# A change to a kernel

A Trainium2 kernel in raw Bass. Each change is traced through the code before it is run; then its result is given, and at the end why.

## The inputs

From the reference program:

~~~python
D_MODEL = 1024
BATCH = 1
SEQ = 512
DEPTH = 1
HEAD_DIM = 64
A_HEADS = 4
IDX_HEADS = 8
IDX_DIM = 32
DSA_TOPK_MAX = 256
B_HEADS = 4
B_KV_HEADS = 2
WINDOW = 128
C_HEADS = 4
MOBA_BLOCK = 256
MOBA_TOPK = 3
MOBA_Q_CHUNK = 64
D_HEADS = 4
Q_BLOCK = 128
N_BRANCH = 4
BRANCH_WIDTH = 4 * HEAD_DIM
PEER_HEADS = 8
N_KEYS = 128
N_EXPERTS = N_KEYS * N_KEYS
PEER_QDIM = 128
PEER_TOPK = 16
PEER_CHUNK = 128
LN_EPS = 1e-5
NEG_INF = -1e30
DEEPNORM_ALPHA = (2 * DEPTH) ** 0.25
DEEPNORM_BETA = (8 * DEPTH) ** -0.25
IN_WIDTHS = (
    A_HEADS * HEAD_DIM, HEAD_DIM, HEAD_DIM,
    IDX_HEADS * IDX_DIM, IDX_DIM, IDX_HEADS,
    B_HEADS * HEAD_DIM, B_KV_HEADS * HEAD_DIM, B_KV_HEADS * HEAD_DIM,
    C_HEADS * HEAD_DIM, C_HEADS * HEAD_DIM, C_HEADS * HEAD_DIM,
    D_HEADS * HEAD_DIM, D_HEADS * HEAD_DIM, D_HEADS * HEAD_DIM,
    N_BRANCH * D_MODEL,
)
IN_COLS = sum(IN_WIDTHS)
V_COLUMN_GROUPS = (2, 8, 11, 14)
kernel_name = 'hybrid_dsa_swa_moba_stickbreak_peer'
def setup_inputs(seed: int = 0) -> dict:
    key = jax.random.key(seed)
    ks = jax.random.split(key, 13)
    nrm = lambda k, shape: jax.random.normal(k, shape, jnp.float32)
    x = nrm(ks[0], (BATCH, SEQ, D_MODEL))
    bounds = np.concatenate([[0], np.cumsum(IN_WIDTHS)])
    col_scale = np.ones((IN_COLS,), np.float32)
    for gi in V_COLUMN_GROUPS:
        col_scale[bounds[gi]:bounds[gi + 1]] = DEEPNORM_BETA
    w_in = nrm(ks[1], (DEPTH, D_MODEL, IN_COLS)) * (D_MODEL ** -0.5) * jnp.asarray(col_scale)
    w_branch = nrm(ks[2], (DEPTH, N_BRANCH, BRANCH_WIDTH, D_MODEL)) * (BRANCH_WIDTH ** -0.5 * DEEPNORM_BETA)
    w_out = nrm(ks[3], (DEPTH, D_MODEL, D_MODEL)) * (D_MODEL ** -0.5 * DEEPNORM_BETA)
    attn_sinks = 0.5 * nrm(ks[4], (DEPTH, B_HEADS))
    ln1_g = 1.0 + 0.02 * nrm(ks[5], (DEPTH, D_MODEL))
    ln1_b = 0.02 * nrm(ks[6], (DEPTH, D_MODEL))
    peer_wq = nrm(ks[7], (DEPTH, D_MODEL, PEER_HEADS * PEER_QDIM)) * (D_MODEL ** -0.5)
    peer_subkeys = nrm(ks[8], (DEPTH, PEER_HEADS, 2, N_KEYS, PEER_QDIM // 2)) * ((PEER_QDIM // 2) ** -0.5)
    peer_u = nrm(ks[9], (DEPTH, N_EXPERTS, D_MODEL)) * (D_MODEL ** -0.5 * DEEPNORM_BETA)
    peer_v = nrm(ks[10], (DEPTH, N_EXPERTS, D_MODEL)) * ((PEER_HEADS * PEER_TOPK) ** -0.5 * DEEPNORM_BETA)
    ln2_g = 1.0 + 0.02 * nrm(ks[11], (DEPTH, D_MODEL))
    ln2_b = 0.02 * nrm(ks[12], (DEPTH, D_MODEL))
    return {'x': x, 'w_in': w_in, 'w_branch': w_branch, 'w_out': w_out, 'attn_sinks': attn_sinks,
            'ln1_g': ln1_g, 'ln1_b': ln1_b, 'peer_wq': peer_wq, 'peer_subkeys': peer_subkeys,
            'peer_u': peer_u, 'peer_v': peer_v, 'ln2_g': ln2_g, 'ln2_b': ln2_b}
def setup_inputs(seed=0):
    import zlib
    import numpy as np
    out = dict(_drawn_inputs(seed))
    spreads = {}
    factors = {'attn_sinks': 8.0,
     'ln1_g': 2.697,
     'ln1_b': 2.731,
     'peer_wq': 4.89,
     'peer_subkeys': 4.872,
     'peer_u': 5.183,
     'peer_v': 4.875,
     'ln2_g': 2.827,
     'ln2_b': 2.887}
    for name, (base, spread) in spreads.items():
        noise = np.random.default_rng([zlib.crc32(name.encode()), seed]).standard_normal(out[name].shape)
        drawn = base * np.exp(spread * noise) if base else spread * noise
        out[name] = jnp.asarray(drawn.astype(out[name].dtype))
    for name, factor in factors.items():
        out[name] = (out[name] * factor).astype(out[name].dtype)
    return out
~~~

## The kernel

This version passes the check below. Parts that the changes do not touch are left out, as marked.

~~~python
import concourse.bass as bass
from concourse import mybir
F32 = mybir.dt.float32
F32R = mybir.dt.float32r
U32 = mybir.dt.uint32
F16 = mybir.dt.float16
ALU = mybir.AluOpType
ACT = mybir.ActivationFunctionType
P = 128
S = 512
NT = S // P
DM = 1024
KC = DM // P
HD = 64
SCALE = HD ** -0.5
NH = 4
IH, ID = 8, 32
IDX_SCALE = (IH * ID) ** -0.5
TOPK = 128
EH, EK = 8, 16
NK = 128
ALPHA = 2.0 ** 0.25
EPS = 1e-5
BIG = 1.0e30
UNSEEN = -2.0e38
TAKEN = -3.0e38
SLOPES = [2.0 ** (-8.0 * i / 12) for i in range(1, 13)]
N_IDX = 3
N_FIRST = N_IDX + 6
N_FILL = 29
N_ATT = N_FIRST + N_FILL
N_MERGE = 24
U_OUT = N_ATT + N_MERGE
U_WQ = U_OUT + KC
U_EXP = U_WQ + KC
U_VAL = U_EXP + P
U_END = U_VAL + P
RAW = 4
HI_AHEAD = 3
WARM = 16
LO_AHEAD = 2
TOK = 32
BANK_EXP = N_ATT + 16
DT = S - P
NB = DT // TOK
N_QUAD = DT // 4
MARKED = 8
N_MARK = DT // MARKED
PIECES = 2
GATE_SCALE = 2.0 ** 15
FIRST_UNITS, ROUTE_UNITS, MARK_UNITS = 16, 14, 16
TAIL = FIRST_UNITS + 3 * (ROUTE_UNITS + MARK_UNITS)
ROUTE_DOTS, MARK_DOTS = (3, 6, 6), 30
U_SLOTS, V_SLOTS = 5, 6
FMA_START, FMA_END = 2, P - 12
KEPT = 8
GATE_GROUP, GELU_GROUP = 16, 4
def routed_at(j):
    return FIRST_UNITS + (j - 1) * (ROUTE_UNITS + MARK_UNITS)
def dots_before(b):
    return sum(ROUTE_DOTS[:b]) + MARK_DOTS * b
def dots_by(k):
    if k < FIRST_UNITS:
        return 0
    b, at = divmod(k - FIRST_UNITS, ROUTE_UNITS + MARK_UNITS)
    if k >= TAIL:
        return min(P, dots_before(3) + (P - dots_before(3)) * (k - TAIL + 1) // (P - TAIL - 4))
    if at < ROUTE_UNITS:
        return dots_before(b) + ROUTE_DOTS[b] * max(0, at - 6) // (ROUTE_UNITS - 7)
    return dots_before(b) + ROUTE_DOTS[b] + MARK_DOTS * (at - ROUTE_UNITS + 1) // MARK_UNITS
HEADS = [("C", h) for h in range(NH)] + [("D", h) for h in range(NH)] + \
        [("B", h) for h in (0, 2, 1, 3)] + [("A", h) for h in range(NH)]
Y_SLOT = {"A": 0, "B": 2, "C": 4, "D": 6}
SET = {"C": 0, "B": 0, "D": 6, "A": 6}
SLOPE = {"A": SLOPES[0::3], "B": SLOPES[1::3], "C": SLOPES[2::3]}
V_CHUNK = {"A": 0, "C": 1, "D": 3, "B": 5}
UNITS = [("proj", s) for s in (6, 7, 9)] + [("proj", s) for s in range(6)] + \
        [("proj", 6 + s) for s in range(6)] + [("gate", g) for g in (0, 1)] + \
        [("proj", s) for s in (0, 1, 2, 4)] + [("gate", g) for g in (2, 3, 4)] + \
        [("proj", s) for s in (6, 7, 8)] + [("gate", g) for g in range(5, 16)]
assert len(UNITS) == N_ATT
V_UNITS = {2: (9, 0), 7: (4, 1), 8: (5, 2), 13: (10, 3), 14: (11, 4), 20: (4, 5)}
QK_DONE = {"C": 7, "D": 13, "B": 20, "A": 27}
MERGE = []
for _c in range(KC):
    if _c >= NH:
        MERGE += [("gate", 4 * _c + _n) for _n in range(4)]
    MERGE.append(("branch", _c))
assert len(MERGE) == N_MERGE
Y_SPLIT = {25: (0, 1), 26: (2,), 27: (3,), 28: (4,), 29: (5,), 30: (6,)}
N_ITEM = 32
CHOICES = [3] * 8 + [1] * 8 + [2] * 8
assert sum(CHOICES) == 3 * TOPK // 8
V_ORDER = sorted(V_UNITS)
def filled_by(s):
    return 4 if s < -1 else KC + (KC * N_FILL - KC) * (s + 1) // N_ITEM
def units_in(s):
    return range(N_FIRST + (filled_by(s - 1) if s >= 0 else 0) // KC, N_FIRST + filled_by(s) // KC)
def kind_of(s):
    return HEADS[2 * (s // 4)][0]
def soft_item(s):
    return s if s < 8 else s - 8
def keys_of(kind, t):
    return (max(t - 1, 0) * P, (1 if t == 0 else 2) * P) if kind == "B" else (0, (t + 1) * P)
def row_at(kind, t):
    return 2 * P * t if kind == "B" else P * t * (t + 1) // 2
def col_at(kt):
    return S * kt - P * kt * (kt - 1) // 2
def peer_block(nc, xT, x_rows, w_units, u_units, v_rows, u_rows, sinks, ln1_g, ln1_b, subk, ln2_g, ln2_b,
               gelu_d, gate_d, out):
    base = 16512
    def at(name, kb, shape, dt=F32):
        return nc.alloc_sbuf_tensor_at(name, shape, dt, offset=base + int(kb * 1024))
    raw = at("raw", 0, [P, RAW, DM])
    w_hi = at("w_hi", 16, [P, RAW, DM], F32R)
# ... lines 116 to 118 left out
    R = 80
    projT = at("projT", R + 0, [P, 12, S])
    v_tok = at("v_tok", R + 24, [P, 6, NT, P])
    gates = at("gates", R + 36, [P, 16, S])
    y = at("y", R + 68, [P, 8, S])
    x_raw = at("x_raw", R + 68, [P, KC, S])
    row = [at(f"row{i}", R + 84 + 4 * i, [P, 2, S]) for i in range(2)]
    ls = [at(f"ls{i}", R + 92 + 4 * i, [P, 2, S]) for i in range(2)]
    bias = ls[0]
    colw = [at(f"colw{i}", R + 100 + 4 * i, [P, 2, S]) for i in range(2)]
    tmp = at("tmp", R + 108, [P, 2, S])
    dist = at("dist", R + 113, [P, S])
    dist_w = at("dist_w", R + 115, [P, 2 * P])
    dist_a = at("dist_a", R + 116, [P, 1280])
    ident = at("ident", R + 121, [P, P])
    neg_after = at("neg_after", R + 121.5, [P, P])
    neg_ones = at("neg_ones", R + 122, [P, P])
    hide = at("hide", R + 123, [P, P])
    unseen = at("unseen", R + 123.5, [P, P])
    iota = at("iota", R + 124, [P, P])
    small = at("small", R + 124.5, [P, 160])
    numbers = at("numbers", R + 125.25, [P, P, MARKED], F16)
    mx, nbias, rsum, esink, rinv = (small[:, 8 * i:8 * i + 8].rearrange("p (a t) -> p a t", a=2) for i in range(5))
    top8 = small[:, 40:48]
    sink_t = small[:, 48:52]
    sink8 = small[:, 52:56]
    stats = small[:, 56:104].rearrange("p (t a s) -> p t a s", t=4, a=2)
    mean_var = small[:, 104:112].rearrange("p (t s) -> p t s", t=4)
    var_eps = small[:, 112:116]
    stdev = small[:, 116:120]
    rstd = small[:, 120:124]
    newton = small[:, 124:128]
    keep_hi = [at(f"keep_hi{i}", R + 52 + 4 * i, [P, 2, S], F32R) for i in range(2)]
    keep_lo = [at(f"keep_lo{i}", R + 60 + 4 * i, [P, 2, S], F32R) for i in range(2)]
    after_r = at("after_r", R + 112, [P, P], F32R)
    ones_r = at("ones_r", R + 112.5, [P, P], F32R)
    y_hi = [at(f"y_hi{g}", R + kb, [P, S], F32R) for g, kb in enumerate((32, 34, 0, 2, 4, 6, 8, 10))]
    y_lo = [at(f"y_lo{g}", R + kb, [P, S], F32R) for g, kb in enumerate((12, 14, 18, 20, 22, 26, 28, 30))]
    x_tok = at("x_tok", R + 68, [P, NT, DM])
    m_hi = at("m_hi", R + 84, [P, KC, S], F32R)
    m_lo = at("m_lo", R + 100, [P, KC, S], F32R)
    prod = [at("prod0", R + 24, [P, S]), at("prod1", R + 16, [P, S]),
            at("prod2", R + 116, [P, S]), at("prod3", R + 118, [P, S])]
    wq_hi = at("wq_hi", R + 36, [P, RAW, DM], F32R)
    wq_lo = at("wq_lo", R + 52, [P, RAW, DM], F32R)
    ln_g = at("ln_g", R + 0, [P, DM])
    ln_b = at("ln_b", R + 4, [P, DM])
    sk_raw = at("sk_raw", R + 8, [P, EH, 2 * NK])
    sk_hi = at("sk_hi", R + 16, [P, EH, 2 * NK], F32R)
    sk_lo = at("sk_lo", R + 24, [P, EH, 2 * NK], F32R)
    q_hi = at("q_hi", R + 84, [P, EH, S], F32R)
    q_lo = at("q_lo", R + 100, [P, EH, S], F32R)
    sub = at("sub", R + 36, [P, NT, 2 * EH * NK])
    cand = at("cand", R + 0, [P, EH, 10, 8])
    s_top = at("s_top", R + 8, [P, EH, 2, EK])
    i_top = at("i_top", R + 9, [P, EH, 2, EK], U32)
    c_top = at("c_top", R + 10, [P, EH, EK])
    c_pos = at("c_pos", R + 10.5, [P, EH, EK], U32)
    c_row = at("c_row", R + 11, [P, EH * EK])
    c_col = at("c_col", R + 11.5, [P, EH * EK])
    c_line, c_low, c_eight = (at(f"c_part{i}", R + 4 + 0.5 * i, [P, EH * EK], U32) for i in range(3))
    c_last, c_second, c_other = (at(f"c_part{i}", R + 4 + 0.5 * i, [P, EH * EK]) for i in range(3, 6))
    pick = at("pick", R + 12, [P, 3, P])
    marks = at("marks", R + 14.5, [P, 4, P], F16)
    g_sum = at("g_sum", R + 15.5, [P, 2, EH])
    match = at("match", R + 28, [P, 2, P, MARKED], F16)
    left = at("left", R + 16, [P, 3, P, MARKED], F16)
    right = [at(f"right{i}", R + kb, [P, 3, P, MARKED], F16) for i, kb in enumerate((22, 2))]
    gelu_t = at("gelu_t", R + 32, [P, 2, DT])
    stage = [at(f"stage{i}", R + 84 + 16 * i, [P, P, TOK]) for i in range(2)]
    eid = at("eid", R + 121.5, [P, P], U32)
    g_own = at("g_own", R + 122, [P, P])
    h_own = at("h_own", R + 122.5, [P, P])
    w_own = at("w_own", R + 123, [P, P])
    u_got = [at(f"u_got{i}", R + kb, [P, DM]) for i, kb in enumerate((36, 40, 116, 44, 48))]
    v_got = [at(f"v_got{i}", R + 84 + 4 * i, [P, DM]) for i in range(V_SLOTS)]
    own = [at(f"own{i}", R + 108 + 4 * i, [P, DM]) for i in range(2)]
    gate_in = [at("gate_in0", R + 0, [P, NB, GATE_GROUP, TOK]), at("gate_in1", 48, [P, NB, GATE_GROUP, TOK])]
    gelu_in = [at(f"gelu_in{i}", R + 56 + 6 * i, [P, GELU_GROUP, DT]) for i in range(2)]
    gh_hi = at("gh_hi", R + 24, [P, 4, DT], F32R)
    gh_lo = at("gh_lo", R + 30, [P, 4, DT], F32R)
    gh = at("gh", R + 52, [P, 2, DT])
    ln2_gt = at("ln2_gt", 72, [P, DM])
    ln2_bt = at("ln2_bt", 76, [P, DM])
    ps = nc.alloc_psum_tensor("ps", [P, 8, S], F32)
    def sem(name):
        return nc.alloc_semaphore(name)
    const_in, kidx_in, xtok_in, ln_in, sk_in, ln2_in, out_done = (sem(n) for n in (
        "const_in", "kidx_in", "xtok_in", "ln_in", "sk_in", "ln2_in", "out_done"))
# ... lines 208 to 229 left out
    route_step, gexp_in, gexp_done, pick_set, pickT_full, pickT_set = (sem(n) for n in (
        "route_step", "gexp_in", "gexp_done", "pick_set", "pickT_full", "pickT_set"))
    match_set, right_set, gate_full, gate_read, marks_step, numbers_set = (sem(n) for n in (
        "match_set", "right_set", "gate_full", "gate_read", "marks_step", "numbers_set"))
    stage_out = [sem(f"stage_out{i}") for i in range(2)]
    eid_set, dot_done, own_gelu, fma_done, own_x = (sem(n) for n in (
# ... lines 236 to 242 left out
    def wait_lo(engine, n):
        if n < U_EXP + LO_AHEAD:
            engine.wait_ge(lo_done, n + 1)
        else:
            first = U_EXP + LO_AHEAD
            if n < first + P:
                engine.wait_ge(lo_pool, n - first + 1)
            else:
                engine.wait_ge(lo_dve, n - first - P + 1)
    def hi_of(n):
        return (wq_hi if U_WQ <= n < U_WQ + RAW else w_hi)[:, n % RAW, :]
    def lo_of(n):
        return (wq_lo if U_WQ <= n < U_WQ + RAW else w_lo)[:, n % RAW, :]
    def pair_slot(p):
        return Y_SLOT[HEADS[2 * p][0]] + p % 2
    def branch_bank(c, n):
        return ps[:, (2 + n if c >= NH else (7, 6, 4, 5)[n] if c % 2 else (2, 3, 0, 1)[n]), :]
    def merged(c):
        return prod[1][:] if c == KC - 1 else branch_bank(c, 3)
    def index_bank(s):
        return ps[:, 2 + s % 4, :]
    with nc.Block() as block:
        @block.sync
        def _(sp):
            def load_unit(n, src):
                if n >= RAW:
                    wait_lo(sp, n - RAW)
                sp.dma_start(raw[:, n % RAW, :], src).then_inc(raw_in[n % RAW], 16)
# ... lines 271 to 273 left out
            for n in range(1, RAW):
                load_unit(n, w_units[n])
            sp.dma_start(sink_t, sinks.to_broadcast([P, NH])).then_inc(const_in, 16)
            for n in range(RAW, U_OUT):
                load_unit(n, w_units[n])
# ... lines 279 to 283 left out
            sp.wait_ge(unit_done, U_OUT)
            sp.dma_start(ln_g[:], ln1_g.to_broadcast([P, DM])).then_inc(ln_in, 16)
            sp.dma_start(ln_b[:], ln1_b.to_broadcast([P, DM])).then_inc(ln_in, 16)
            sp.wait_ge(sk_zero, 1)
            for half in range(2):
# ... lines 289 to 292 left out
            def load_gates(g, part):
# ... lines 294 to 296 left out
                if g == 0:
                    half = GATE_GROUP // 2
                    first = (P - KEPT, 0)[part]
                    sp.dma_start(gate_in[slot][:, :, half * part:half * part + half, :],
                                 gate_d[:, :, first:first + half, :].rearrange("b p j t -> p b j t"))\
                        .then_inc(gate_back[slot], 16)
                else:
                    first = GATE_GROUP * g - KEPT
                    sp.dma_start(gate_in[slot][:, 3 * part:3 * part + 3, :, :],
                                 gate_d[3 * part:3 * part + 3, :, first:first + GATE_GROUP, :]
                                 .rearrange("b p j t -> p b j t")).then_inc(gate_back[slot], 16)
            def load_gelu(m):
                sp.wait_ge(gh_set, GELU_GROUP * (m - 1))
                for s in range(2):
                    sp.wait_ge(gelu_out[s], 16 * (2 * m - 2))
                first = GELU_GROUP * m - KEPT
                sp.dma_start(gelu_in[m % 2][:], gelu_d[:, first:first + GELU_GROUP, :])\
                    .then_inc(gelu_back[m % 2], 16)
            for j in range(P):
# ... lines 316 to 323 left out
            for j in range(P):
                load_unit(U_VAL + j, v_rows[:, (j - KEPT) % P, :])
                if j == 5:
                    sp.wait_ge(unit_done, U_VAL)
                    sp.dma_start(ln2_gt[:], ln2_g.to_broadcast([P, DM])).then_inc(ln2_in, 16)
                    sp.dma_start(ln2_bt[:], ln2_b.to_broadcast([P, DM])).then_inc(ln2_in, 16)
                if j % GELU_GROUP == 0 and j >= 8 and j // GELU_GROUP < P // GELU_GROUP:
                    load_gelu(j // GELU_GROUP)
# ... lines 332 to 344 left out
        def _(pool):
            step = [0]
            def link(ins):
                step[0] += 1
                ins.then_inc(const_step, 1)
                pool.wait_ge(const_step, step[0])
            def select(t, op, fill, base, pattern, mult):
                link(pool.affine_select(out=t, in_=t, compare_op=op, fill=fill, base=base, pattern=pattern,
                                        channel_multiplier=mult))
            def split_lo(n, in_loop=0):
                pool.wait_ge(hi_done, in_loop + n + 1)
                pool.tensor_tensor(lo_of(n), raw[:, n % RAW, :], hi_of(n).bitcast(F32),
                                   ALU.subtract).then_inc(lo_done, 1)
            def times_g(t, g_tile, norm_sem, done):
                pool.wait_ge(norm_sem, t + 1)
                pool.tensor_tensor(x_tok[:, t, :], x_tok[:, t, :], g_tile[:], ALU.mult).then_inc(done, 1)
            exact = dict(allow_small_or_imprecise_dtypes=True)
            link(pool.memset(ident[:], 0.0))
            select(ident[:], ALU.not_equal, 1.0, 0, [[-1, P]], 1)
            split_lo(0)
            link(pool.iota(dist[:], pattern=[[-1, S]], base=S - P, channel_multiplier=1, **exact))
            select(dist[:], ALU.is_ge, BIG, S - P, [[-1, S]], 1)
            link(pool.memset(unseen[:], 0.0))
            select(unseen[:], ALU.is_ge, UNSEEN, 0, [[-1, P]], 1)
            split_lo(1)
            link(pool.iota(dist_w[:], pattern=[[-1, 2 * P]], base=P, channel_multiplier=1, **exact))
            select(dist_w[:], ALU.is_ge, BIG, P, [[-1, 2 * P]], 1)
            select(dist_w[:], ALU.is_gt, BIG, 0, [[1, 2 * P]], -1)
            split_lo(2)
            link(pool.memset(hide[:], 0.0))
            select(hide[:], ALU.is_gt, -BIG, 0, [[1, P]], -1)
            split_lo(3)
            link(pool.memset(neg_after[:], -1.0))
            select(neg_after[:], ALU.is_gt, 0.0, 0, [[-1, P]], 1)
            link(pool.memset(neg_ones[:], -1.0))
            pool.iota(iota[:], pattern=[[1, P]], base=0, channel_multiplier=0, **exact).then_inc(consts, 1)
            pool.iota(numbers[:], pattern=[[1, P], [0, MARKED]], base=0, channel_multiplier=0, **exact)\
                .then_inc(numbers_set, 1)
            for n in range(4, U_EXP + LO_AHEAD):
                if n == U_WQ + RAW:
                    pool.wait_ge(sk_hi_set, 1)
                    pool.tensor_tensor(sk_lo[:], sk_raw[:], sk_hi[:].bitcast(F32), ALU.subtract)\
                        .then_inc(sk_lo_set, 1)
                if n == U_OUT + 4:
                    pool.wait_ge(unit_done, U_OUT)
                    pool.memset(sk_raw[:], 0.0).then_inc(sk_zero, 1)
                split_lo(n)
            def expert_lo(k):
                n = U_EXP + k + LO_AHEAD
                pool.wait_ge(hi_done, n + 1)
                pool.tensor_tensor(w_lo[:, n % RAW, :], raw[:, n % RAW, :], w_hi[:, n % RAW, :].bitcast(F32),
                                   ALU.subtract).then_inc(lo_pool, 1)
            def get_u(e):
                if e >= U_SLOTS:
                    pool.wait_ge(dot_done, e - U_SLOTS + 1)
                elif e == 3:
                    pool.wait_ge(pick_set, 2)
                pool.indirect_dma_start(
                    out=u_got[e % U_SLOTS][:], out_offset=None, in_=u_rows,
                    in_offset=bass.IndirectOffsetOnAxis(ap=eid[:, e:e + 1], axis=0)).then_inc(u_in[e % U_SLOTS], 16)
            def get_v(e):
                if e >= V_SLOTS:
                    pool.wait_ge(fma_done, e - V_SLOTS + 1)
                pool.indirect_dma_start(
                    out=v_got[e % V_SLOTS][:], out_offset=None, in_=v_rows.rearrange("p a d -> (p a) d"),
                    in_offset=bass.IndirectOffsetOnAxis(ap=eid[:, e:e + 1], axis=0)).then_inc(v_in[e % V_SLOTS], 16)
            got = [0]
            def rows_to(n):
                while got[0] < min(n, P):
                    get_u(got[0])
                    got[0] += 1
# ... lines 416 to 433 left out
        def _(act):
            def split_hi(n):
                act.wait_ge(raw_in[n % RAW], 16 * (n // RAW + 1))
                if U_WQ <= n < U_WQ + RAW:
                    act.wait_ge(prod_set, 4 * KC)
                elif U_WQ + RAW <= n < U_EXP:
                    act.wait_ge(unit_done, n - 2 * RAW + 1)
                elif n >= RAW:
                    act.wait_ge(unit_done, n - RAW + 1)
                act.activation(hi_of(n), raw[:, n % RAW, :], ACT.Copy).then_inc(hi_done, 1)
            def projected(n):
                kind, k = UNITS[n]
                act.wait_ge(unit_done, n + 1)
                act.activation(projT[:, k, :] if kind == "proj" else gates[:, k, :], ps[:, n % 2, :], ACT.Copy)\
                    .then_inc(bank_read, 1)
            def v_to_tokens(n):
                act.wait_ge(vt_full, V_ORDER.index(n) + 1)
                act.activation(v_tok[:, V_UNITS[n][1]], ps[:, n % 2, :].rearrange("p (t c) -> p t c", t=NT),
                               ACT.Copy).then_inc(vt_read, 1)
            def relu_scores(first):
                for s in range(first, first + 4):
                    act.wait_ge(score_full, s + 1)
                    if s >= 2:
                        act.wait_ge(idx_added, s - 1)
                    n = (s // IH + 2) * P
                    act.activation(tmp[:, s % 2, :n], index_bank(s)[:, :n], ACT.Relu, scale=IDX_SCALE)\
                        .then_inc(relu_done, 1)
# ... lines 461 to 481 left out
            def keep_high(s):
                n = keys_of("D", s % 4)[1]
                act.wait_ge(softplus_set, s - 8 + 1)
                if s - 8 >= 2:
                    act.wait_ge(t_full, s - 1)
                act.activation(keep_hi[s % 2][:, :, :n], row[s % 2][:, :, :n], ACT.Copy).then_inc(keep_hi_set, 1)
            def weights(s):
                n = keys_of(kind_of(s), s % 4)[1]
                if kind_of(s) != "D":
                    act.wait_ge(t_full, s + 1)
                    if s >= 2:
                        act.wait_ge(pv_done, 2 * (s - 1))
                    act.activation(colw[s % 2][:, :, :n], ps[:, 4:6, :n], ACT.Copy).then_inc(t_read_act, 1)
                else:
                    act.wait_ge(t_read_dve, s - 8 + 1)
                    act.activation(colw[s % 2][:, :, :n], colw[s % 2][:, :, :n], ACT.Exp).then_inc(weight_exp, 1)
            def unit(n):
                if n + HI_AHEAD < U_END:
                    split_hi(n + HI_AHEAD)
                projected(n)
# ... lines 502 to 545 left out
            def merged_high(c):
                act.wait_ge(merge_step, 3 * c + 3)
                act.activation(m_hi[:, c, :], merged(c), ACT.Copy).then_inc(m_hi_set, 1)
            late = 0
            for k, (kind, c) in enumerate(MERGE):
                n = N_ATT + k
                if k > 0:
                    split_hi(n + HI_AHEAD)
                    if MERGE[k - 1][0] == "branch":
                        merged_high(MERGE[k - 1][1])
                if kind == "gate":
                    act.wait_ge(unit_done, n + 1)
                    act.wait_ge(prod_set, 4 * (c // 4 - NH) + 4)
# ... lines 559 to 569 left out
            def root(t, var_sem, std_sem):
                act.wait_ge(var_sem, t + 1)
                act.activation(stdev[:, t:t + 1], var_eps[:, t:t + 1], ACT.Sqrt).then_inc(std_sem, 1)
            def hT_high(t):
                act.wait_ge(hT_full, t + 1)
                act.activation(tok_hi[:, :, t * P:(t + 1) * P],
                               ps[:, 2 * t:2 * t + 2, :].rearrange("p a (c q) -> p (a c) q", c=4), ACT.Copy)\
                    .then_inc(hT_hi, 1)
# ... lines 578 to 601 left out
            def gelu_of(j):
                act.wait_ge(unit_done, U_EXP + j + 1)
                kept = j - (P - KEPT)
                if kept >= 0:
                    to = gelu_in[kept // GELU_GROUP][:, kept % GELU_GROUP, :]
                    act.activation(to, ps[:, j % 2, 0:DT], ACT.Gelu).then_inc(bank_read, 1)
                else:
                    if j >= 2:
                        act.wait_ge(gelu_out[j % 2], 16 * (j // 2))
                    act.activation(gelu_t[:, j % 2, :], ps[:, j % 2, 0:DT], ACT.Gelu).then_inc(bank_read, 1)
                    act.wait_ge(bank_read, BANK_EXP + j + 1)
                    act.dma_start(gelu_d[:, j, :], gelu_t[:, j % 2, :]).then_inc(gelu_out[j % 2], 16)
            def expert_unit(j):
                split_hi(U_EXP + j + HI_AHEAD)
                gelu_of(j)
            def take_gates(q):
                body, quad = q // 8, q % 8
                act.wait_ge(gate_full, q + 1)
                if quad == 0 and body >= 2:
                    act.wait_ge(stage_out[body % 2], 16 * (body // 2))
                act.activation(stage[body % 2][:, :, 4 * quad:4 * quad + 4],
                               ps[:, 2 + q % 3, :].rearrange("p (t j) -> p j t", t=4), ACT.Copy,
                               scale=1.0 / GATE_SCALE).then_inc(gate_read, 1)
                if quad == 7:
                    store_gates(body)
            def store_gates(body):
                act.wait_ge(gate_read, 8 * body + 8)
                act.dma_start(gate_d[body].rearrange("p j t -> p (j t)"),
                              stage[body % 2][:].rearrange("p j t -> p (j t)")).then_inc(stage_out[body % 2], 16)
            def gate_exp(b):
                act.wait_ge(gexp_in, b + 1)
                act.activation(pick[:, 2, :], pick[:, 2, :], ACT.Exp).then_inc(gexp_done, 1)
# ... lines 634 to 651 left out
            def finish_norm(t):
                root(t, var2_set, std2_set)
                act.wait_ge(shift_set, t + 1)
                act.activation(x_tok[:, t, :], x_tok[:, t, :], ACT.Identity, scale=rstd[:, t:t + 1],
                               bias=newton[:, t:t + 1]).then_inc(norm2_set, 1)
            def gh_high(j):
                act.wait_ge(gh_set, j + 1)
                if j >= 4:
                    act.wait_ge(unit_done, U_VAL + j - 3)
                act.activation(gh_hi[:, j % 4, :], gh[:, j % 2, :], ACT.Copy).then_inc(gh_hi_set, 1)
# ... lines 662 to 681 left out
        def _(dve):
            step = [0]
            def link(ins):
                step[0] += 1
                ins.then_inc(dve_step, 1)
                dve.wait_ge(dve_step, step[0])
# ... lines 688 to 710 left out
            def choose_keys(r):
                t = r // (TOPK // 8) + 1
                n, o = (t + 1) * P, row_at("A", t)
                left_over = dist_a[:, o:o + n]
                link(dve.max(top8, left_over))
                link(dve.match_replace(left_over, top8, left_over, TAKEN))
                if r % (TOPK // 8) == TOPK // 8 - 1:
                    link(dve.tensor_scalar(left_over, left_over, 0.5 * (TAKEN + UNSEEN), BIG, ALU.is_gt, ALU.mult))
                    link(dve.tensor_tensor(left_over, left_over, dist[:, S - n:S], ALU.add))
# ... lines 720 to 780 left out
            def weights(s):
                if kind_of(s) != "D":
                    return
                n = keys_of("D", s % 4)[1]
                dve.wait_ge(t_full, s + 1)
                dve.wait_ge(pv_done, 2 * (s - 1))
                sums = ps[:, 4:6, :].rearrange("p a (u b q) -> p b (a u) q", u=2, b=2)
                dve.tensor_tensor(colw[s % 2][:, :, :n].rearrange("p b (k q) -> p b k q", q=P), sums[:, :, :n // P, :],
                                  ls[s % 2][:, :, :n].rearrange("p b (k q) -> p b k q", q=P), ALU.add)\
                    .then_inc(t_read_dve, 1)
            def keep_low(s):
                n = keys_of("D", s % 4)[1]
                dve.wait_ge(keep_hi_set, s - 8 + 1)
                dve.tensor_tensor(keep_lo[s % 2][:, :, :n], row[s % 2][:, :, :n], keep_hi[s % 2][:, :, :n].bitcast(F32),
                                  ALU.subtract).then_inc(keep_lo_set, 1)
            def store_y(p):
                dve.wait_ge(pv_done, 2 * (4 * p + 4))
                dve.tensor_copy(y[:, pair_slot(p), :], ps[:, 6 + p % 2, :]).then_inc(y_set, 1)
            def y_low(p, y_):
                dve.wait_ge(y_hi_set, p + 1)
                dve.tensor_tensor(y_lo[pair_slot(p)][:], y_, y_hi[pair_slot(p)][:].bitcast(F32), ALU.subtract)\
                    .then_inc(y_lo_set, 1)
# ... lines 803 to 833 left out
            def merged_low(c):
                dve.wait_ge(m_hi_set, c + 1)
                dve.tensor_tensor(m_lo[:, c, :], merged(c), m_hi[:, c, :].bitcast(F32), ALU.subtract).then_inc(m_set, 1)
# ... lines 837 to 852 left out
            def newton_root(t):
                one = slice(t, t + 1)
                link(dve.reciprocal(rstd[:, one], stdev[:, one]))
                link(dve.tensor_scalar(newton[:, one], var_eps[:, one], rstd[:, one], rstd[:, one], ALU.mult, ALU.mult))
                link(dve.tensor_scalar(newton[:, one], newton[:, one], -0.5, 1.5, ALU.mult, ALU.add))
                link(dve.tensor_scalar(rstd[:, one], rstd[:, one], newton[:, one], None, ALU.mult))
# ... lines 859 to 894 left out
            def hT_low(t):
                dve.wait_ge(hT_hi, t + 1)
                dve.tensor_tensor(tok_lo[:, :, t * P:(t + 1) * P],
                                  ps[:, 2 * t:2 * t + 2, :].rearrange("p a (c q) -> p (a c) q", c=4),
                                  tok_hi[:, :, t * P:(t + 1) * P].bitcast(F32), ALU.subtract).then_inc(hT_lo, 1)
            def add_sum(t):
                z = x_tok[:, t, :]
                link(dve.scalar_tensor_tensor(
                    z.rearrange("p (a n) -> p a n", a=2), z.rearrange("p (a n) -> p a n", a=2), ALPHA,
                    ps[:, 2 * t:2 * t + 2, :], ALU.mult, ALU.add))
# ... lines 905 to 917 left out
            def settled(ins):
                n_step[0] += 1
                ins.then_inc(route_step, 1)
                dve.wait_ge(route_step, n_step[0])
            def value_lo(k):
                n = U_VAL + k + LO_AHEAD
                dve.wait_ge(hi_done, n + 1)
                dve.tensor_tensor(w_lo[:, n % RAW, :], raw[:, n % RAW, :], w_hi[:, n % RAW, :].bitcast(F32),
                                  ALU.subtract).then_inc(lo_dve, 1)
            def dot(e):
                dve.wait_ge(u_in[e % U_SLOTS], 16 * (e // U_SLOTS + 1))
                dve.tensor_tensor_reduce(
                    out=u_got[e % U_SLOTS][:], in0=u_got[e % U_SLOTS][:], in1=ps[:, 6:8, :].rearrange("p a n -> p (a n)"), scale=1.0, scalar=0.0,
                    op0=ALU.mult, op1=ALU.add, accum_out=h_own[:, e:e + 1]).then_inc(dot_done, 1)
            def fma(e):
                dve.wait_ge(v_in[e % V_SLOTS], 16 * (e // V_SLOTS + 1))
                if e < 2:
                    dve.tensor_scalar(own[e][:], v_got[e % V_SLOTS][:], w_own[:, e:e + 1], None, ALU.mult)\
                        .then_inc(fma_done, 1)
                else:
                    dve.wait_ge(fma_done, e - 1)
                    dve.scalar_tensor_tensor(own[e % 2][:], v_got[e % V_SLOTS][:], w_own[:, e:e + 1], own[e % 2][:],
                                             ALU.mult, ALU.add).then_inc(fma_done, 1)
            def route(b, dots_here=lambda: None):
# ... lines 942 to 962 left out
                dve.tensor_tensor(cand[:, :, 0:2, :].rearrange("p h a c -> p h (a c)"),
                                  s1[:, :, 0:1].to_broadcast([P, EH, EK]), s2, ALU.add)
                dve.tensor_tensor(cand[:, :, 2:9, :], s1[:, :, 1:8].unsqueeze(3).to_broadcast([P, EH, 7, 8]),
                                  s2[:, :, 0:8].unsqueeze(2).to_broadcast([P, EH, 7, 8]), ALU.add)
                settled(dve.tensor_tensor(cand[:, :, 9, :], s1[:, :, 8:16], s2[:, :, 0:1].to_broadcast([P, EH, 8]),
                                          ALU.add))
                dots_here()
# ... lines 970 to 982 left out
                dve.tensor_tensor(pick[:, 2, :].rearrange("p (h k) -> p h k", h=EH), c_top[:],
                                  c_top[:, :, 0:1].to_broadcast([P, EH, EK]), ALU.subtract).then_inc(gexp_in, 1)
                for h in range(EH):
                    ins = dve.max_index(c_pos[:, h, 8:16], c_top[:, h, 8:16], rows[:, h, :])
# ... lines 987 to 990 left out
                settled(dve.tensor_scalar(c_eight[:], pos, 7, 8, ALU.bitwise_and, ALU.bitwise_or))
                dve.scalar_tensor_tensor(c_last[:], c_line[:], 9.0, c_eight[:], ALU.is_equal, ALU.mult)
                dve.scalar_tensor_tensor(c_second[:], c_line[:], 1.0, c_eight[:], ALU.is_equal, ALU.mult)
                settled(dve.scalar_tensor_tensor(c_other[:], c_line[:], 9.0, c_low[:], ALU.is_lt, ALU.mult))
                dve.scalar_tensor_tensor(c_row[:], c_line[:], -1.0, c_last[:], ALU.add, ALU.max)
# ... lines 996 to 1001 left out
                for p, rank in ((0, c_row), (1, c_col)):
                    settled(dve.tensor_tensor(hot, rank[:].unsqueeze(2).to_broadcast([P, EH * EK, EK]),
                                              iota[:, 0:EK].unsqueeze(1).to_broadcast([P, EH * EK, EK]),
                                              ALU.is_equal))
                    by_head = hot.rearrange("p (h k) c -> p h k c", h=EH)
                    settled(dve.tensor_tensor(by_head, by_head,
                                              i_top[:, :, p, :].unsqueeze(2).to_broadcast([P, EH, EK, EK]), ALU.mult))
                    settled(dve.tensor_reduce(pick[:, p, :], hot, mybir.AxisListType.X, ALU.add))
                    dots_here()
# ... lines 1011 to 1015 left out
                settled(dve.tensor_reduce(g_sum[:, 0, :], g, mybir.AxisListType.X, ALU.add))
                settled(dve.reciprocal(g_sum[:, 1, :], g_sum[:, 0, :]))
                to = g_own if b == 0 else pick[:, 2, :]
                dve.tensor_tensor(to[:].rearrange("p (h k) -> p h k", h=EH), g,
                                  g_sum[:, 1, :].unsqueeze(2).to_broadcast([P, EH, EK]), ALU.mult)\
                    .then_inc(pick_set, 1)
            def spread_picks(b):
                dve.wait_ge(pickT_full, b)
                gate = ps[:, 5, 2 * P:3 * P]
                dve.tensor_copy(marks[:, 0:2, :].rearrange("p a t -> p (a t)"), ps[:, 5, 0:2 * P])
                dve.tensor_scalar(marks[:, 2, :], gate, GATE_SCALE, None, ALU.mult).then_inc(marks_step, 1)
                dve.wait_ge(marks_step, 2 * b - 1)
                dve.scalar_tensor_tensor(marks[:, 3, :], gate, GATE_SCALE, marks[:, 2, :], ALU.mult, ALU.subtract)\
                    .then_inc(marks_step, 1)
                dve.wait_ge(marks_step, 2 * b)
            def mark(m):
                s, tok = m % 3, slice(MARKED * (m % (P // MARKED)), MARKED * (m % (P // MARKED)) + MARKED)
                if m == 0:
                    dve.wait_ge(numbers_set, 1)
                if m >= 3:
                    dve.wait_ge(gate_full, 2 * (m - 2))
                first, second, *gate = (marks[:, a, tok].unsqueeze(1).to_broadcast([P, P, MARKED]) for a in range(2 + PIECES))
                if m >= 2:
                    dve.wait_ge(right_set, m - 1)
                dve.tensor_tensor(match[:, m % 2], numbers[:], second, ALU.is_equal).then_inc(match_set, 1)
                dve.tensor_tensor(left[:, s], numbers[:], first, ALU.is_equal)
                dve.wait_ge(match_set, m + 1)
                for i in range(PIECES):
                    ins = dve.tensor_tensor(right[i][:, s], match[:, m % 2], gate[i], ALU.mult)
                ins.then_inc(right_set, 1)
            def times_gelu(j):
                g, m = j // GATE_GROUP, j // GELU_GROUP
                if j >= 2:
                    dve.wait_ge(gh_lo_set, j - 1)
                if j % GATE_GROUP == 0:
                    dve.wait_ge(gate_back[g % 2], 64 * (g // 2 + 1) - (32 if g % 2 == 0 else 0))
                if j < KEPT:
                    dve.wait_ge(bank_read, BANK_EXP + P - KEPT + j + 1)
                elif j % GELU_GROUP == 0:
                    dve.wait_ge(gelu_back[m % 2], 16 * (m // 2))
                dve.tensor_tensor(gh[:, j % 2, :].rearrange("p (b t) -> p b t", b=NB),
                                  gate_in[g % 2][:, :, j % GATE_GROUP, :],
                                  gelu_in[m % 2][:, j % GELU_GROUP, :].rearrange("p (b t) -> p b t", b=NB), ALU.mult)\
                    .then_inc(gh_set, 1)
            def gh_low(j):
                dve.wait_ge(gh_hi_set, j + 1)
                dve.tensor_tensor(gh_lo[:, j % 4, :], gh[:, j % 2, :], gh_hi[:, j % 4, :].bitcast(F32),
                                  ALU.subtract).then_inc(gh_lo_set, 1)
            def add_ffn(t):
                if t == 0:
                    z = x_tok[:, 0, :]
                    dve.wait_ge(fma_done, P)
                    link(dve.scalar_tensor_tensor(z, z, ALPHA, own[0][:], ALU.mult, ALU.add))
                    link(dve.tensor_tensor(z, z, own[1][:], ALU.add))
                else:
                    dve.wait_ge(ffn_full, t)
                    add_sum(t)
            def settle_tile(t):
                z, one = x_tok[:, t, :], slice(t, t + 1)
                add_ffn(t)
                dve.bn_stats(stats[:, t, 0], z[:, 0:S])
                link(dve.bn_stats(stats[:, t, 1], z[:, S:DM]))
                link(dve.bn_aggr(mean_var[:, t], stats[:, t]))
                dve.tensor_scalar(var_eps[:, one], mean_var[:, t, 1:2], EPS, None, ALU.add).then_inc(var2_set, 1)
                dve.wait_ge(std2_set, t + 1)
                newton_root(t)
                dve.tensor_scalar(newton[:, one], mean_var[:, t, 0:1], rstd[:, one], -1.0, ALU.mult, ALU.mult)\
                    .then_inc(shift_set, 1)
            dots, fmas = [0], [0]
            def dots_to(n):
                while dots[0] < min(n, P):
                    dot(dots[0])
                    dots[0] += 1
            def fmas_to(n):
                while fmas[0] < min(n, P):
                    if fmas[0] == 0:
                        dve.wait_ge(own_gelu, 1)
                        settled(dve.tensor_tensor(w_own[:], g_own[:], h_own[:], ALU.mult))
                    fma(fmas[0])
                    fmas[0] += 1
# ... lines 1096 to 1099 left out
            for b in range(1, NT):
# ... lines 1101 to 1103 left out
                for k in range(MARK_UNITS):
                    mark(P // MARKED * (b - 1) + k)
                    dots_to(dots_by(routed_at(b) + ROUTE_UNITS + k))
            for j in range(TAIL, P):
# ... lines 1108 to 1132 left out
        def _(pe):
            def three(out_, l_hi, l_lo, r_hi, r_lo, start, stop):
                pe.matmul(out_, l_hi, r_hi, start=start, stop=False)
                pe.matmul(out_, l_hi, r_lo, start=False, stop=False)
                return pe.matmul(out_, l_lo, r_hi, start=False, stop=stop)
            def project(n, bank):
                wait_lo(pe, n)
                s = n % RAW
                tokens = slice(P, S) if n >= U_EXP else slice(0, S)
                to = ps[:, bank, 0:DT] if n >= U_EXP else ps[:, bank, :]
                for c in range(KC):
                    cols = slice(c * P, (c + 1) * P)
                    last = three(to, w_hi[:, s, cols], w_lo[:, s, cols], tok_hi[:, c, tokens], tok_lo[:, c, tokens],
                                 c == 0, c == KC - 1)
                last.then_inc(unit_done, 1)
            def att_ready(n):
                if n >= 2:
                    pe.wait_ge(bank_read, n - 1)
                if n - 2 in V_UNITS:
                    pe.wait_ge(vt_read, V_ORDER.index(n - 2) + 1)
            def att_unit(n):
                att_ready(n)
                project(n, n % 2)
            def v_to_tokens(n):
                pe.wait_ge(bank_read, n + 1)
                for t in range(NT):
                    last = pe.transpose(ps[:, n % 2, t * P:(t + 1) * P], projT[:, V_UNITS[n][0], t * P:(t + 1) * P],
                                        ident[:])
                last.then_inc(vt_full, 1)
            def index_scores(first):
                pe.wait_ge(kidx_in, 4 * 16)
                for s in range(first, first + 4):
                    t, h = s // IH + 1, s % IH
                    rows = slice(ID * (h % 4), ID * (h % 4) + ID)
                    if s >= 4:
                        pe.wait_ge(relu_done, s - 3)
                    pe.matmul(index_bank(s)[:, :(t + 1) * P], projT[rows, 6 + h // 4, t * P:(t + 1) * P],
                              projT[rows, 8, :(t + 1) * P], start=True, stop=True).then_inc(score_full, 1)
# ... lines 1171 to 1192 left out
            def wait_t_read(s):
                if kind_of(s) == "D":
                    pe.wait_ge(t_read_dve, s - 8 + 1)
                else:
                    pe.wait_ge(t_read_act, soft_item(s) + 1)
# ... lines 1198 to 1293 left out
            def warm_up():
                pe.wait_ge(const_step, 2)
                for _ in range(WARM):
                    pe.matmul(ps[:, 7, 0:P], ident[:], ident[:], start=True, stop=True)
# ... lines 1298 to 1342 left out
            late = 0
            for k, (kind, c) in enumerate(MERGE):
                n = N_ATT + k
                if kind == "gate":
                    pe.wait_ge(bank_read, max(N_ATT + late - 1, N_ATT))
                    if late == 0:
# ... lines 1349 to 1356 left out
            def add_tile(n, t, l_hi, l_lo, start, stop, column):
                s = n % RAW
                tile_ = slice(column * P, (column + 1) * P)
                h = [(ps[:, 2 * t + a, :], w_hi[:, s, a * S:a * S + S], w_lo[:, s, a * S:a * S + S]) for a in range(2)]
                for o, wh, wl in h:
                    pe.matmul(o, l_hi[:, tile_], wh, start=start, stop=False)
                    pe.matmul(o, l_hi[:, tile_], wl, start=False, stop=False)
                for o, wh, wl in h:
                    last = pe.matmul(o, l_lo[:, tile_], wh, start=False, stop=stop)
                return last
            def last_halves(first, t, operands, column):
                tile_ = slice(column * P, (column + 1) * P)
                for a in range(2):
                    o, cols = ps[:, 2 * t + a, :], slice(a * S, a * S + S)
                    for k in range(RAW):
                        s, (l_hi, l_lo) = (first + k) % RAW, operands(k)
                        last = three(o, l_hi[:, tile_], l_lo[:, tile_], w_hi[:, s, cols], w_lo[:, s, cols],
                                     False, k == RAW - 1)
                    last.then_inc(last_full, 1)
            def last_units(first, tiles, ready, operands, full, between, before=0):
                for t in tiles:
                    for k in range(RAW):
                        n = first + k
                        if t == tiles[0]:
                            wait_lo(pe, n)
# ... lines 1382 to 1388 left out
            def transpose_h(t):
                pe.wait_ge(h_set, t + 1)
                for c in range(KC):
                    last = pe.transpose(ps[:, 2 * t + c // 4, (c % 4) * P:(c % 4 + 1) * P],
                                        x_tok[:, t, c * P:(c + 1) * P], ident[:])
                last.then_inc(hT_full, 1)
            def project_half(n, bank, half):
                if half == 0:
                    pe.wait_ge(lo_done, n + 1)
                tokens = slice(half * S // 2, (half + 1) * S // 2)
                for c in range(KC):
                    cols = slice(c * P, (c + 1) * P)
                    last = three(ps[:, bank, tokens], hi_of(n)[:, cols], lo_of(n)[:, cols],
                                 tok_hi[:, c, tokens], tok_lo[:, c, tokens], c == 0, c == KC - 1)
                if half == 1:
                    last.then_inc(unit_done, 1)
# ... lines 1405 to 1438 left out
                    tile_ = slice(t * P, (t + 1) * P)
                    last = three(ps[:, 2 + f % 4, 2 * NK * a:2 * NK * a + 2 * NK], q_hi[:, h, tile_], q_lo[:, h, tile_],
                                 sk_hi[:, h, :], sk_lo[:, h, :], True, True)
                last.then_inc(sub_full, 1)
            def expert_unit(j):
                if j >= 2:
                    pe.wait_ge(bank_read, BANK_EXP + j - 1)
                project(U_EXP + j, j % 2)
            def turn_picks(b):
                pe.wait_ge(pick_set, b + 1)
                for k in range(3):
                    last = pe.transpose(ps[:, 5, k * P:(k + 1) * P], pick[:, k, :], ident[:])
                last.then_inc(pickT_full, 1)
            def gates_of(q):
                s = q // 2 % 3
                pe.wait_ge(right_set, q // 2 + 1)
                if q >= 3:
                    pe.wait_ge(gate_read, q - 2)
                for t in range(4):
                    at_ = 4 * (q % 2) + t
                    for i in range(PIECES):
                        last = pe.matmul(ps[:, 2 + q % 3, t * P:(t + 1) * P], left[:, s, :, at_], right[i][:, s, :, at_],
                                         start=i == 0, stop=i == PIECES - 1)
                last.then_inc(gate_full, 1)
            for j in range(1, FIRST_UNITS):
                expert_unit(j)
            pe.wait_ge(sub_set, 16)
            for b in range(1, NT):
                for k in range(ROUTE_UNITS):
                    expert_unit(routed_at(b) + k)
                turn_picks(b)
                for k in range(MARK_UNITS):
                    expert_unit(routed_at(b) + ROUTE_UNITS + k)
                    for quad in (2 * k, 2 * k + 1):
                        gates_of(32 * (b - 1) + quad)
            for j in range(TAIL, P):
                expert_unit(j)
            def value_unit(j):
                n = U_VAL + j
                wait_lo(pe, n)
                pe.wait_ge(gh_lo_set, j + 1)
                for t in range(1, NT):
                    last = add_tile(n, t, gh_hi[:, j % 4, :], gh_lo[:, j % 4, :], j == 0, False, t - 1)
                last.then_inc(unit_done, 1)
# ... lines 1483 to 1488 left out
def _unit(w):
    return w.reshape(KC, P, P).transpose(1, 0, 2).reshape(P, DM)
def kernel(x, w_in, w_branch, w_out, attn_sinks, ln1_g, ln1_b, peer_wq, peer_subkeys,
# ... lines 1492 to 1495 left out
    a = {k: np.asarray(v) for k, v in dict(
        x=x, w_in=w_in, w_branch=w_branch, w_out=w_out, sinks=attn_sinks, ln1_g=ln1_g, ln1_b=ln1_b,
        wq=peer_wq, subk=peer_subkeys, u=peer_u, v=peer_v, ln2_g=ln2_g, ln2_b=ln2_b).items()}
    names = ["qa", "ka", "va", "qi", "ki", "wi", "qb", "kb", "vb", "qc", "kc", "vc", "qd", "kd", "vd", "g"]
    widths = [256, 64, 64, 256, 32, 8, 256, 128, 128, 256, 256, 256, 256, 256, 256, 4 * DM]
    ends = np.cumsum(widths)
    w = {n: a["w_in"][0][:, e - m:e] for n, m, e in zip(names, widths, ends)}
    def two(n):
        return [w[n][:, :P], w[n][:, P:]]
    cat = lambda *p: np.concatenate(p, axis=1)
    gate = [w["g"][:, (g % 4) * DM + (g // 4) * P:(g % 4) * DM + (g // 4) * P + P] for g in range(32)]
    qb = w["qb"].reshape(DM, 2, 2, HD).transpose(0, 2, 1, 3).reshape(DM, 256)
    proj = two("qi") + [cat(w["va"], w["ki"], w["wi"], w["va"][:, :24])] + \
        two("qc") + two("kc") + two("vc") + two("qd") + two("kd") + two("vd") + \
        [qb[:, :P], qb[:, P:], w["kb"], w["vb"]] + two("qa") + [cat(w["ka"], w["ka"])]
    by_pair = a["w_branch"][0].copy()
    by_pair[1] = by_pair[1].reshape(2, 2, HD, DM).transpose(1, 0, 2, 3).reshape(2 * P, DM)
    proj, units = iter(proj), []
    for kind, k in UNITS:
        units.append(_unit(next(proj) if kind == "proj" else gate[k]))
    for kind, c in MERGE:
        if kind == "gate":
            units.append(_unit(gate[c]))
        else:
            b = by_pair[:, :, c * P:(c + 1) * P].reshape(8, P, P)
# ... lines 1521 to 1538 left out
    args = [nc.dram_tensor(k, v.shape, F32, kind="ExternalInput").ap() for k, v in arrays.items()]
    args.append(nc.dram_tensor("gelu_d", (P, P, DT), F32, kind="Internal").ap())
    args.append(nc.dram_tensor("gate_d", (NB, P, P, TOK), F32, kind="Internal").ap())
    args.append(nc.dram_tensor("out", (S, DM), F32, kind="ExternalOutput").ap())
# ... lines 1543 to 1546 left out
~~~

## The check

Each version is built for the chip and then run in the instruction-level simulator with its race detector on. The run must end, and the outputs must be finite and agree with the reference within bounds. A version can fail by a data race, a semaphore race, a deadlock, NaN or inf, wrong values, a read of memory that it has not written, or a refusal by the build. The simulator fills memory that was never written with NaN and refuses most reads of bytes that still belong to an earlier tile.

## Change 1, to the kernel above

~~~diff
--- before.py
+++ after.py
@@ -137,7 +137,7 @@
     unseen = at("unseen", R + 123.5, [P, P])
     iota = at("iota", R + 124, [P, P])
     small = at("small", R + 124.5, [P, 160])
-    numbers = at("numbers", R + 125.25, [P, P, MARKED], F16)
+    numbers = at("numbers", R + 120, [P, P, 2], F16)
     mx, nbias, rsum, esink, rinv = (small[:, 8 * i:8 * i + 8].rearrange("p (a t) -> p a t", a=2) for i in range(5))
     top8 = small[:, 40:48]
     sink_t = small[:, 48:52]
@@ -181,9 +181,9 @@
     pick = at("pick", R + 12, [P, 3, P])
     marks = at("marks", R + 14.5, [P, 4, P], F16)
     g_sum = at("g_sum", R + 15.5, [P, 2, EH])
-    match = at("match", R + 28, [P, 2, P, MARKED], F16)
-    left = at("left", R + 16, [P, 3, P, MARKED], F16)
-    right = [at(f"right{i}", R + kb, [P, 3, P, MARKED], F16) for i, kb in enumerate((22, 2))]
+    match = at("match", R + 28, [P, 2, MARKED // 2, P, 2], F16)
+    left = at("left", R + 16, [P, 3, MARKED // 2, P, 2], F16)
+    right = [at(f"right{i}", R + kb, [P, 3, MARKED // 2, P, 2], F16) for i, kb in enumerate((22, 2))]
     gelu_t = at("gelu_t", R + 32, [P, 2, DT])
     stage = [at(f"stage{i}", R + 84 + 16 * i, [P, P, TOK]) for i in range(2)]
     eid = at("eid", R + 121.5, [P, P], U32)
@@ -378,7 +378,7 @@
             select(neg_after[:], ALU.is_gt, 0.0, 0, [[-1, P]], 1)
             link(pool.memset(neg_ones[:], -1.0))
             pool.iota(iota[:], pattern=[[1, P]], base=0, channel_multiplier=0, **exact).then_inc(consts, 1)
-            pool.iota(numbers[:], pattern=[[1, P], [0, MARKED]], base=0, channel_multiplier=0, **exact)\
+            pool.iota(numbers[:], pattern=[[1, P], [0, 2]], base=0, channel_multiplier=0, **exact)\
                 .then_inc(numbers_set, 1)
             for n in range(4, U_EXP + LO_AHEAD):
                 if n == U_WQ + RAW:
@@ -1034,11 +1034,13 @@
                     dve.wait_ge(numbers_set, 1)
                 if m >= 3:
                     dve.wait_ge(gate_full, 2 * (m - 2))
-                first, second, *gate = (marks[:, a, tok].unsqueeze(1).to_broadcast([P, P, MARKED]) for a in range(2 + PIECES))
+                first, second, *gate = (marks[:, a, tok].rearrange("p (g t) -> p g t", t=2).unsqueeze(2)
+                                        .to_broadcast([P, MARKED // 2, P, 2]) for a in range(2 + PIECES))
+                each = numbers[:].unsqueeze(1).to_broadcast([P, MARKED // 2, P, 2])
                 if m >= 2:
                     dve.wait_ge(right_set, m - 1)
-                dve.tensor_tensor(match[:, m % 2], numbers[:], second, ALU.is_equal).then_inc(match_set, 1)
-                dve.tensor_tensor(left[:, s], numbers[:], first, ALU.is_equal)
+                dve.tensor_tensor(match[:, m % 2], each, second, ALU.is_equal).then_inc(match_set, 1)
+                dve.tensor_tensor(left[:, s], each, first, ALU.is_equal)
                 dve.wait_ge(match_set, m + 1)
                 for i in range(PIECES):
                     ins = dve.tensor_tensor(right[i][:, s], match[:, m % 2], gate[i], ALU.mult)
@@ -1457,8 +1459,8 @@
                 for t in range(4):
                     at_ = 4 * (q % 2) + t
                     for i in range(PIECES):
-                        last = pe.matmul(ps[:, 2 + q % 3, t * P:(t + 1) * P], left[:, s, :, at_], right[i][:, s, :, at_],
-                                         start=i == 0, stop=i == PIECES - 1)
+                        last = pe.matmul(ps[:, 2 + q % 3, t * P:(t + 1) * P], left[:, s, at_ // 2, :, at_ % 2],
+                                         right[i][:, s, at_ // 2, :, at_ % 2], start=i == 0, stop=i == PIECES - 1)
                 last.then_inc(gate_full, 1)
             for j in range(1, FIRST_UNITS):
                 expert_unit(j)
~~~

### Trace

1. The diff, hunk by hunk.
 - `numbers` moves from `R + 125.25`, shape `[P, P, MARKED]`, to `R + 120`, shape `[P, P, 2]`, still fp16.
 - `match`, `left` and `right` change from `[.., P, MARKED]` to `[.., MARKED // 2, P, 2]`.
 - The Pool iota that writes `numbers` takes pattern `[[1, P], [0, 2]]`. Its place in the program and `numbers_set` stay.
 - `mark(m)` builds 4-D views: `first`, `second` and `gate` from `marks`, and `each` from `numbers`.
 - `gates_of(q)` picks columns by `at_ // 2` and `at_ % 2`. Banks `2 + q % 3` and all semaphores are unchanged.

2. Sizes of the reshaped work tiles. `match` holds 2*4*128*2 = 2048 fp16 values, 4096 bytes, R+28 to R+32, as before. `left` and each `right` hold 3*4*128*2 = 3072 values, 6144 bytes: R+16 to R+22, R+22 to R+28, and R+2 to R+8. The byte ranges are those of the old shapes.

3. Is the new token layout consistent between writer and reader? For m = 0, `tok` is 0:8, and `rearrange("p (g t) -> p g t", t=2)` puts token 2g+t at (g, t). `unsqueeze(2)` and the broadcast give shape [P, 4, P, 2]. The reader for q = 0 uses `at_` 0..3, hence (0,0), (0,1), (1,0), (1,1). For q = 1, `at_` runs 4..7, hence (2,0) to (3,1). In a middle trip, q = 33: `s` = 16 % 3 = 1, right for m = 16, whose tokens are 0..7 of the next block. The last trip, q = 95, reads m = 47 with `s` = 2 and tokens 124..127. Every token column is matched, so the indexing is right.

4. Are the new operands legal? Each VectorE operand has the partition dimension plus three free dimensions: `each` steps (0, 2, 1) over (4, 128, 2), and the marks view steps (2, 0, 1). The outputs are contiguous SBUF slices. All three tensors are in SBUF, start at partition 0, and are fp16. The steps after dim 0 stay inside the row. The matmul operands are 128 partitions by 128 columns at a step of two fp16 elements, against eight before. This closes cleanly.

5. Do the slot waits still cover the new shapes? `right_set`, `gate_full` and `match_set` are counted per `mark` and per quad, and those counts have not moved. For m = 3, `dve.wait_ge(gate_full, 2)` covers quads 0 and 1, the readers of slot 0. For m = 47, the wait is for 90, covering the quads of m = 44, the earlier user of slot 2. For `match`, m = 2 waits for `right_set` 1, after slot 0 was last read. Nothing opens here.

6. Who else owns the bytes of `numbers`? R+120 for 128*2*2 = 512 bytes gives R+120 to R+120.5. Neighbours, by size:
 - `prod2` and `prod3`: R+116 to R+120. They end where `numbers` begins.
 - `u_got[2]` at `R + 116`: 1024 fp32, 4096 bytes, ending at R+120. No overlap.
 - `ident`: from R+121. No overlap.
 - `dist_a` at `R + 116`, `[P, 1280]` fp32: 5120 bytes, R+116 to R+121. It overlaps. Byte offset 4096 is element 1024, so `numbers` lies on `dist_a` elements 1024 to 1151.

7. Are those `dist_a` elements used? `row_at("A", t)` is 128*t*(t+1)/2: 128 for t=1, 384 for t=2, 768 for t=3. With t = 3, n = 512, so `left_over` covers 768 to 1280, which includes 1024..1151 (keys 256..383). `CHOICES` sums to 48, and r from 32 to 47 gives t = 3. In those rounds `link(dve.match_replace(left_over, top8, left_over, TAKEN))` writes the range. At r = 47 the `tensor_scalar` with `BIG` and the `tensor_tensor` add of `dist` write all of it again.

8. Which write stays, the iota or these? Pool issues the iota of `numbers` once, before `for n in range(4, U_EXP + LO_AHEAD)` starts. It is not repeated in any printed line, and its semaphore is waited for only at `if m == 0: dve.wait_ge(numbers_set, 1)`. The index scores for t = 3 need units 0 to 2 and also `pe.wait_ge(relu_done, ...)`; the key choice follows them. `mark(0)` comes in the routing phase, much later in the VectorE program. The order is therefore iota, then `dist_a`, then the reads by `mark`. The first writer of `dist_a` is in a left-out part, but the printed rounds of `choose_keys` suffice for the overwrite.

9. Could the two writes be a data race first? The iota precedes `split_lo(4)` on Pool, and `lo_done` reaches 5 only after it. The attention stage runs only after units 4 to 8, for which TensorE waits on `lo_done` through `wait_lo`. The Trainium skill says that GpSimd cores may run ahead of one another between instructions, but that an instruction completes only when all eight cores have finished; a core takes its work in FIFO order. Completion of the later split on every core thus puts each core's iota share behind it. The final writes of `choose_keys` for t = 3 sit behind many such units. The reads in `mark` are on VectorE itself, with linked `dve_step` waits after the last writes. No unordered pair shows in the printed lines.

10. What does `mark` read? After r = 47 the fp32 contents are small integer distances for chosen keys, about 1e30 for unchosen or hidden ones, and about 2e30 for both. Each fp32 word is read as two fp16 values at (key, 0) and (key, 1). For 1e30, 0x7149F2CA, the halves are 0xF2CA and 0x7149, both finite and far above 127 in size. For 2e30 the high half is 0x71C9, again finite. For a distance such as 128, 0x43000000, the halves are 0 and 3.5. None is the required row number i. Left-out code may scale `dist_a` afterwards, but no printed line brings back 0..127.

11. Does that give NaN or only wrong numbers? The values go only into `ALU.is_equal` against marks, which gives 0 or 1. The products with gate pieces are finite, and PSUM sums of 128 such products are finite. For most picks no row matches, so the gate entry vanishes; an even token whose index is 0 can match many rows holding ±0. The gate matrix for tokens 128 to 511 is wrong, so three of four output tiles lose or misplace their expert sum. With `peer_v` scaled by 4.875, that part is not small after `add_ffn`.

12. Would a read of unwritten or foreign memory be reported instead? The tensors have fixed addresses in raw form, both names have written the bytes, and no tile release exists. The read finds initialised memory and passes.

13. Weighing: the new layout, the operand patterns and the counts hold. The fault is the address: `numbers` is written at the start and is destroyed by `dist_a` for t = 3 before `mark` reads it, on every schedule. A race report is possible only if some left-out access of `dist_a` comes early, and NaN only if left-out scaling makes such fp16 patterns matter. The forecast is finite but wrong outputs.

Verdict before the run: it gives wrong values (chance of passing: 3 in 100).

### Result

The version read memory that it had not written, or went out of bounds.

~~~text
RuntimeError: Attempt to read data for sbuf tensor numbers_76 (id: 33) accessed memory that's potentially conflicting with
  - dist_a_68 (line 113, 
~~~

## Trying a fix

Steps 6 to 8 found this fault. The message names `numbers_76`, the tensor read, and `dist_a_68`, the conflicting tensor, with its line 113; it is cut after that. The line at fault is `numbers` at `R + 120`; it needs 512 bytes that stay unshared until `mark`.

~~~diff
--- before.py
+++ after.py
@@ -138,5 +138,5 @@
     iota = at("iota", R + 124, [P, P])
     small = at("small", R + 124.5, [P, 160])
-    numbers = at("numbers", R + 120, [P, P, 2], F16)
+    numbers = at("numbers", R + 125.25, [P, P, 2], F16)
     mx, nbias, rsum, esink, rinv = (small[:, 8 * i:8 * i + 8].rearrange("p (a t) -> p a t", a=2) for i in range(5))
     top8 = small[:, 40:48]
~~~

`small` ends at R+125.125, and the smaller `numbers` takes R+125.25 to R+125.75, inside the 2048 bytes that it held alone in the passing version. The iota, `numbers_set` and the new layout stay. The remaining risk is a second fault in the four-dimensional views or the matmul columns that the refused read hid; steps 3 to 5 hold for these, so a pass is likely. Chance of passing: 94 in 100.

The patched version passed the check.

The patch cures the fault: `numbers` gets 512 bytes that no printed line shares, and no wait is added. The run confirms the address together with the new token layout; the patched version was not run on a chip. It gives up only the move to `R + 120`, so R+125.25 to R+125.75 stays taken. Every other hunk of the change remains, and no second place to mend shows.

## Why change 1 failed

The rule that decides the case is the check's own: most reads of bytes that still belong to another tensor are refused, this one among them. It holds for tensors placed at fixed addresses, and the last writer of the bytes counts, so after the rounds of `choose_keys` at t = 3 they no longer belong to `numbers`, which the single iota wrote. Before the change, nothing printed shared the constant's place behind `small`.

A chip would be harmed too, by the code's own addresses: `mark` would compare picks with distance data. Not run on a chip.

The trace in hindsight. Steps 6 to 8 reached the cause. Step 12 went wrong. It said "both names have written the bytes, and no tile release exists. The read finds initialised memory and passes." It assumed that the simulator asks only whether bytes were ever written. The stated check also refuses most reads of bytes that belong to another tile, and the run shows that this applies to tensors placed with `alloc_sbuf_tensor_at`. Step 8 sufficed to place the refusal at the first read in `mark`, before any output could be compared, so step 13 should have ranked a refused read ahead of wrong values.

Step 10's "None is the required row number i" is too strong. Row 0 of `numbers` lies on key 256, whose distance from the queries of t = 3 is 128 to 255; where that key is chosen, the low half of the word is 0, which is the number that row 0 requires. The verdict does not need those values. Steps 3 to 5, on the layout, the operands and the waits, hold, and the patched version passed with all of them in place.

To carry over. When a change moves a long-lived constant to a new fixed address, list every tensor whose bytes overlap that range, even in part, and see whether it is written there between the constant's write and its last read. If one is, the simulator refuses most reads, under the constant's name, of bytes that then still belong to the other tensor, before wrong values can be compared.
